# A change to a kernel

A Trainium2 kernel in Tile. Each change is traced through the code before it is run; then its result is given, and at the end why.

## The inputs

From the reference program:

~~~python
D_MODEL = 2048
BATCH = 1
SEQ = 128
DEPTH = 1
DEC_BATCH = 1
DEC_SEQ = 512
PAST_LEN = 128
GRID_W = 64
NORM_EPS = 1e-6
N_MOD = 6
GDN_HEADS = 8
GDN_DK = 128
GDN_DV = 128
GDN_CONV = 3
GDN_CHUNK = 64
MLA_HEADS = 8
MLA_Q_LORA = 512
MLA_KV_LORA = 512
MLA_NOPE = 128
MLA_ROPE = 64
MLA_DV = 128
MLA_QK = MLA_NOPE + MLA_ROPE
ROPE_THETA = 10000.0
Q_BLOCK = 128
D_FF = 5632
FFN_CONV = 3
GDN_QKV_W = GDN_HEADS * (2 * GDN_DK + GDN_DV)
GDN_OUT_W = GDN_HEADS * GDN_DV
MLA_OUT_W = MLA_HEADS * MLA_DV
MIX_W = GDN_OUT_W + MLA_OUT_W
IN_SPLITS = (GDN_QKV_W, GDN_OUT_W, 2 * GDN_HEADS, 2 * GDN_HEADS, MLA_Q_LORA, MLA_KV_LORA, MLA_ROPE)
IN_COLS = GDN_QKV_W + GDN_OUT_W + 4 * GDN_HEADS + MLA_Q_LORA + MLA_KV_LORA + MLA_ROPE
kernel_name = 'hybrid_gdn_mla_prefix_dit_step'
~~~

The reference program's inputs, by name, type and shape:

~~~text
x_prompt: float32 [1, 128, 2048]
x_sample: float32 [1, 512, 2048]
state_gdn: float32 [1, 1, 2, 8, 128, 128]
cache_mla_ckv: float32 [1, 1, 128, 512]
cache_mla_kpe: float32 [1, 1, 128, 64]
c: float32 [1, 2048]
c_ctx: float32 [2048]
w_ada: float32 [1, 2048, 12288]
b_ada: float32 [1, 12288]
norm1_g: float32 [1, 2048]
w_in: float32 [1, 2048, 5216]
gdn_conv_w: float32 [1, 3, 3072]
gdn_a_log: float32 [1, 2, 8]
gdn_dt_bias: float32 [1, 2, 8]
gdn_norm_g: float32 [1, 128]
mla_q_norm_g: float32 [1, 512]
mla_w_q_b: float32 [1, 512, 1536]
mla_kv_norm_g: float32 [1, 512]
mla_w_kv_b: float32 [1, 512, 2048]
w_out: float32 [1, 2048, 2048]
norm2_g: float32 [1, 2048]
w_up: float32 [1, 2048, 11264]
ffn_conv_w: float32 [1, 3, 11264]
ffn_conv_b: float32 [1, 11264]
w_down: float32 [1, 5632, 2048]
final_norm_g: float32 [2048]
~~~

## The kernel

This version passes the check below. Parts that the changes do not touch are left out, as marked.

~~~python
from contextlib import ExitStack
import concourse.bass as bass
import concourse.tile as tile
from concourse import bass_utils, mybir
from concourse._compat import with_exitstack
F32 = mybir.dt.float32
F32R = mybir.dt.float32r
AF = mybir.ActivationFunctionType
ALU = mybir.AluOpType
AX = mybir.AxisListType
PSUM = bass.MemoryType.PSUM
DRAM = bass.MemoryType.DRAM
P = 128
D = 2048
KT = 16
TL = 512
T = 640
H = 8
EPS = 1e-6
NF = 44
C0 = 192
CH = 320
PW = 641
V_BADA, V_N1, V_N2, V_NF = 0, 96, 112, 128
# ... lines 25 to 30 left out
XB = 9
JA = 5
JB = 6
SY = 2
VB = 2
# ... lines 36 to 41 stand in the diff
    act, dve, pool, pe, sp = nc.scalar, nc.vector, nc.gpsimd, nc.tensor, nc.sync
    def blk(b):
        return slice(b * P, b * P + P) if b < 4 else slice(TL + 1, TL + 1 + P)
    const = ctx.enter_context(tc.tile_pool(name="const", bufs=1))
    wp = ctx.enter_context(tc.tile_pool(name="wp", bufs=2))
    psd = ctx.enter_context(tc.tile_pool(name="psd", bufs=1, space=PSUM))
    dram = ctx.enter_context(tc.tile_pool(name="dram", bufs=1, space=DRAM))
    sst = ctx.enter_context(ExitStack())
    pss = sst.enter_context(tc.tile_pool(name="pss", bufs=4, space=PSUM))
    bank_pool = [pss]
    def bank(name):
        return bank_pool[0].tile([P, 512], F32, tag="s", name=name)
# ... lines 54 to 57 left out
    ident = con[:, K_ID:K_ID + P]
    ones = con[:, K_ONE:K_ONE + P]
    epst = const.tile([P, 1], F32, name="epst")
    dve.memset(epst, EPS)
    mod = const.tile([P, 96, 2], F32, name="mod")
# ... lines 63 to 68 stand in the diff
        return vec[:, i:i + n]
    plan = [a["w_in"][p, kg] for p in range(20) for kg in range(4)] + [a["w_in_last"][kg] for kg in range(4)]
    for q2 in range(4):
        plan.append(a["w_qn"][q2])
        if q2 % 2 == 0:
            plan.append(a["w_qr"][q2 // 2])
        plan += [a["w_kn"][q2], a["w_v"][q2]]
    plan += [a["w_out"][p, kg] for p in range(8) for kg in range(4)]
    plan += [a["w_up"][p, kg] for kg in (0, 2, 1, 3) for p in range(2)]
# ... lines 78 to 80 left out
    def w_load(i):
        if i < len(plan) and i not in raws_:
            n = plan[i].shape[-1]
            raws_[i] = (wp.tile([P, 4, 256], F32, tag="wraw", name="wraw"), n)
            sp.dma_start(raws_[i][0][:, :, 0:n], plan[i])
    def split_chunk(raw, n, pl, bufs, on_pool=False):
        hi = pl.tile([P, 4, 256], F32R, tag="whi", name="whi", bufs=bufs)
        act.copy(hi[:, :, 0:n], raw[:, :, 0:n])
        lo = pl.tile([P, 4, 256], F32R, tag="wlo", name="wlo", bufs=bufs)
        (pool if on_pool else dve).tensor_tensor(lo[:, :, 0:n], raw[:, :, 0:n], hi.bitcast(F32)[:, :, 0:n], ALU.subtract)
        return hi, lo
    def w_split(i):
        if i < len(plan) and i not in parts:
            w_load(i)
            parts[i] = split_chunk(*raws_[i], wp, 2, i in pooled)
    def w_next():
# ... lines 97 to 102 left out
        raws_.pop(i, None)
        return parts.pop(i)
    bg = []
    def spawn(gen):
        bg.append([gen, 0])
    fill = {"step": 3.0, "due": 0.0, "gen": None}
    def fill_tick(n=1.0):
        if fill["gen"]:
            fill["due"] += n / fill["step"]
            while fill["due"] >= 1.0:
                fill["due"] -= 1.0
                next(fill["gen"], None)
    def tick():
        fill_tick()
        for e in list(bg):
            if e[1] > 0:
                e[1] -= 1
                continue
# ... lines 121 to 124 left out
    def drain():
        while bg:
            tick()
    def mm3(ps_list, wts, k, col, movs, start, stop):
        hi, lo = wts
        mh, ml = movs
        for n, (w, m) in enumerate(((hi, mh), (hi, ml), (lo, mh))):
            for out, sl in ps_list:
                pe.matmul(out, w[:, k, col:col + P], m[:, sl],
                          start=start and n == 0, stop=stop and n == 2)
    nmm = [0]
    def hi_pass(outs, wts, col, mov, start, ticks=True):
        for k in range(4):
            for n, m in enumerate(mov(k)):
# ... lines 139 to 158 stand in the diff
                before(kg)
            w = w_next()
# ... lines 161 to 173 stand in the diff
    def col_sums(acc):
        ps = ps_pair(0)
        for o, sl in tok_chunks(ps):
            pe.matmul(o, ones, acc[:, sl], start=True, stop=True)
        return ps[:, C0:C0 + T]
    csil = const.tile([P, KT, 2], F32, name="csil")
# ... lines 180 to 192 stand in the diff
                pe.matmul(ps[0:4, 0:256], cond[:, kt, :], lo[:, k, :], start=False, stop=kt == 15)
        m4 = pl.tile([4, 256], F32, name="m4", bufs=2)
        act.copy(m4, ps[0:4, 0:256])
        ps2 = bank("ada_ps2")
        for j in range(2):
            pe.matmul(ps2[:, 2 * j:2 * j + 2], m4[:, j * P:(j + 1) * P], con[0:4, K_COMB:K_COMB + 2],
                      start=True, stop=True)
        dve.tensor_tensor(mod[:, 2 * c:2 * c + 2, :], ps2[:, 0:4].rearrange("p (j c) -> p j c", c=2),
                          v1(V_BADA + 2 * c, 2).unsqueeze(2).broadcast_to([P, 2, 2]), ALU.add)
    def gain(first, vg, c):
# ... lines 203 to 233 stand in the diff
            if k2 == 0:
                acc = pl.tile([P, 2, 256], F32, tag="aacc", name="aacc", bufs=2)
# ... lines 236 to 262 stand in the diff
        dve.tensor_tensor(cond[:, :, 2:4], csil, cond.bitcast(F32)[:, :, 0:2], ALU.subtract)
        xs = xp.tile([P, KT, T], F32, name="xs")
        for c in range(8):
            sp.dma_start(xs[:, 2 * c:2 * c + 2, :], a["x"][:, 2 * c:2 * c + 2, :])
        acc = xp.tile([P, T], F32, name="acc1")
        for kt in range(KT):
            if kt == 0:
                act.activation(acc, xs[:, 0, :], AF.Square)
            else:
                sq = xp.tile([P, T], F32, tag="sq", name="sq", bufs=2)
                act.activation(sq, xs[:, kt, :], AF.Square)
                dve.tensor_tensor(acc, acc, sq, ALU.add)
        rb = xp.tile([P, T], F32, name="rb1")
        rstd_bcast(rb, col_sums(acc), 1.0 / D)
        def first(kg):
# ... lines 278 to 291 stand in the diff
    sp.dma_start(Dm0[:, 0:512], a["masks"])
    cr = {}
    for n, name in enumerate(("gtr", "ltr", "bfr", "bbr", "idr")):
        cr[name] = gp.tile([P, P], F32R, name=name)
        pool.tensor_copy(cr[name], Dm0[:, n * P:(n + 1) * P] if n < 4 else ident)
    raws = []
    for i in range(2):
        r = gz.tile([P, 643], F32, name=f"raw{i}")
        for z in (0, 513, 642):
            pool.memset(r[:, z:z + 1], 0.0)
# ... lines 302 to 313 stand in the diff
    gh = gp.tile([P, 5, 16], F32R, name="gh")
    gl_ = gp.tile([P, 5, 16], F32R, name="gl_")
    beta = gp.tile([P, 5, 16], F32, name="beta")
    eg = gp.tile([P, 5, 16], F32, name="eg")
    neg = gp.tile([P, 5, 16], F32, name="neg")
    edec = gp.tile([P, 5, 16], F32, name="edec")
# ... lines 320 to 330 stand in the diff
        tmp = gp.tile([P, 2, 5, P], F32, name="tmp", tag="Dm")
        tmp = tmp.rearrange("p d b c -> p (d b c)")
        abt = tmp[:, 0:160].rearrange("p (b c) -> p b c", c=32)
        dve.tensor_copy(abt, pt[:, 0:160].rearrange("p (b c) -> p b c", c=32))
        par = tmp[:, 160:192]
        sp.dma_start(par, a["gdn_par"])
        x, e, u, l, g, gc = (tmp[:, 256 + 80 * i:336 + 80 * i].rearrange("p (b c) -> p b c", c=16) for i in range(6))
        dve.tensor_tensor(x, abt[:, :, 0:16], par[:, 16:32].unsqueeze(1).broadcast_to([P, 5, 16]), ALU.add)
        dve.scalar_tensor_tensor(e, x, -1.0, x, ALU.mult, ALU.max)
        act.activation(e, e, AF.Exp, scale=-1.0)
        dve.tensor_scalar(u, e, 1.0, None, ALU.add)
        act.activation(l, u, AF.Ln)
        dve.scalar_tensor_tensor(g, u, -1.0, e, ALU.add, ALU.subtract)
        dve.reciprocal(u, u)
        dve.scalar_tensor_tensor(g, g, -1.0, u, ALU.mult, ALU.mult)
# ... lines 346 to 348 left out
        dve.tensor_scalar(par[:, 0:16], par[:, 0:16], -1.0, None, ALU.mult)
        dve.tensor_tensor(g, l, par[:, 0:16].unsqueeze(1).broadcast_to([P, 5, 16]), ALU.mult)
        act.activation(e, abt[:, :, 16:32], AF.Exp, scale=-1.0)
# ... lines 352 to 354 left out
        dve.tensor_tensor(gl_, g, gh.bitcast(F32), ALU.subtract)
        pc = bank("gc_ps")
# ... lines 357 to 363 left out
        dve.tensor_scalar(neg, eg, -1.0, None, ALU.mult)
        dve.tensor_tensor(edec, pcv[:, 2], gc, ALU.subtract)
        act.activation(edec, edec, AF.Exp)
        act.activation(egl, pcv[:, 2], AF.Exp)
    def gdn(h, st):
        kq = st["kq"]
        hs = (slice(h, h + 1), slice(8 + h, 9 + h))
        def gmask(d):
            msk = con[:, (K_LE, K_GE)[d]:(K_LE, K_GE)[d] + P].unsqueeze(1).broadcast_to([P, 5, P])
            out = []
            for nm, src in (("gmh", gh), ("gml", gl_)):
                gm = gp.tile([P, 5, P], F32R, name=nm)
                pool.tensor_tensor(gm, msk, src.bitcast(F32)[:, :, 8 * d + h].unsqueeze(2).broadcast_to([P, 5, P]),
                                   ALU.mult)
                out.append(gm)
            return out
        gm = gmask(0)
        ktok = gp.tile([P, 5, P], F32, name="ktok", bufs=2)
        pt = bank("kt_ps")
        for b in range(4):
            pe.transpose(pt[:, b * P:(b + 1) * P], kq[:, 0, blk(b)], ident)
        pt2 = bank("kt_ps")
        pe.transpose(pt2[:, 0:P], kq[:, 0, blk(4)], ident)
        act.copy(ktok[:, 0:4, :], pt.rearrange("p (b c) -> p b c", c=P))
        act.copy(ktok[:, 4, :], pt2[:, 0:P])
        yield 1
        sm = gz.tile([P, 8, 5], F32, name="sm", bufs=2)
        st["sm"] = sm
        ss, lnk, rki, rec = sm[:, 0, :], sm[:, 1, :], sm[:, 2, :], sm[:, 3, :]
        for b in range(5):
            jk = gp.tile([P, P], F32, name="jk")
# ... lines 395 to 397 left out
        act.activation(rki, lnk, AF.Exp, scale=0.5)
        dve.reciprocal(rec, ss)
        cc = gp.tile([P, 3, 2, 5], F32, name="cc", bufs=2)
# ... lines 401 to 471 left out
        for lev in (32, 64):
            todo = []
# ... lines 474 to 480 left out
            P1 = gp.tile([P, 2, 5, 64], F32, name="P1")
# ... lines 482 to 494 left out
            if lev == 32:
                for d, pr, sa, sb, tcol in todo:
                    if pr == d:
                        pw = bank("lv_ps")
                        for b in range(5):
                            pe.matmul(pw[sb, b * lev:(b + 1) * lev], W[sb, d, b, sb], P1[sb, d, b, 0:lev],
# ... lines 501 to 504 left out
        while "v" not in st or "IT" not in st:
            yield 1
        IT, vT = st["IT"], st["v"]
        Sh = gp.tile([P, 4, 2, P], F32, name="Sh")
        for d in range(2):
            sp.dma_start(Sh[:, 3 * d, d, :], a["state"][d, h])
        vp = gz.tile([P, 5, P], F32, name="vp")
        pt = bank("vt_ps")
        for b in range(4):
            pe.transpose(pt[:, b * P:(b + 1) * P], vT[:, blk(b)], ident)
        pt2 = bank("vt_ps")
        pe.transpose(pt2[:, 0:P], vT[:, blk(4)], ident)
        act.activation(vp[:, 4, :], pt2[:, 0:P], AF.Copy, scale=rki[:, 4:5])
        for b in (0, 3, 1, 2):
            act.activation(vp[:, b, :], pt[:, b * P:(b + 1) * P], AF.Copy, scale=rki[:, b:b + 1])
        yield 1
        def vnew(bs, r):
            pv = bank("v_ps")
# ... lines 523 to 525 left out
        def scaled(bs, pv, upd):
            vs = gp.tile([P, 2, P], F32, name="vs") if upd else None
            for d in range(2):
                if upd:
                    dve.tensor_scalar(vs[:, d, :], pv[:, d * P:(d + 1) * P], cc[:, 2, d, bs[d]:bs[d] + 1], None,
                                      ALU.mult)
                act.activation(W[:, d, bs[d], :], pv[:, d * P:(d + 1) * P], AF.Copy,
                               scale=cc[:, 0, d, bs[d]:bs[d] + 1])
            return vs
        def s_upd(bs, vs):
            pn = bank("s_ps")
# ... lines 537 to 539 left out
        def outp(b):
            po = bank("o_ps")
            for d in range(2):
                pe.matmul(po[:, 0:P], IT[:, d, b, :], W[:, d, b, :], start=d == 0, stop=d == 1)
            if b < 4:
                pq_ = bank("qs_ps")
                pe.matmul(pq_[:, 0:256], kq[:, 1, blk(b)], Sh[:, b, :, :], start=True, stop=True)
            act.copy(vp[:, b, :], po[:, 0:P])
            if b < 4:
                for d in range(2):
                    dve.scalar_tensor_tensor(vp[:, b, :], pq_[:, d * P:(d + 1) * P], eg[:, b, hs[d]], vp[:, b, :],
                                             ALU.mult, ALU.add)
        def osq(b):
            jk = gp.tile([P, P], F32, name="jk")
# ... lines 554 to 556 left out
        for s in range(4):
            bs = (s, 3 - s)
            pk = bank("ks_ps")
            for d in range(2):
                pe.matmul(pk[:, d * P:(d + 1) * P], kq[:, 0, blk(bs[d])], Sh[:, bs[d], d, :], start=True, stop=True)
            r = gp.tile([P, 2, P], F32, name="r")
            for d in range(2):
                dve.scalar_tensor_tensor(r[:, d, :], pk[:, d * P:(d + 1) * P], neg[:, bs[d], hs[d]],
# ... lines 565 to 571 stand in the diff
            if s == 3:
                for b in (1, 2):
                    outp(b)
            yield SY
            if s == 0:
# ... lines 577 to 585 left out
            if s < 3:
                pn = s_upd(bs, vs)
                for d in range(2):
                    dve.scalar_tensor_tensor(Sh[:, bs[d] + 1 - 2 * d, d, :], Sh[:, bs[d], d, :],
                                             egl[:, bs[d], hs[d]], pn[:, d * P:(d + 1) * P], ALU.mult, ALU.add)
# ... lines 591 to 594 left out
        osq(0)
        osq(3)
        dve.scalar_tensor_tensor(sm[:, 5, :], sm[:, 5, :], 1.0 / P, sm[:, 4, :], ALU.mult, ALU.add)
        act.activation(sm[:, 6, :], sm[:, 5, :], AF.Ln)
        act.activation(sm[:, 7, :], sm[:, 6, :], AF.Exp, scale=-0.5)
# ... lines 600 to 609 stand in the diff
            pe.transpose(pt[:, b * P:(b + 1) * P], vp[:, b, :], ident)
        pt2 = bank("ot_ps")
        pe.transpose(pt2[:, 0:P], vp[:, 4, :], ident)
        dve.scalar_tensor_tensor(mo[:, 0:TL], pt, v1(V_GN), zs[:, 0:TL], ALU.mult, ALU.mult)
        dve.scalar_tensor_tensor(mo[:, TL:T], pt2[:, 0:P], v1(V_GN), zs[:, TL:T], ALU.mult, ALU.mult)
        sp.dma_start(mix_d[h], mo)
    def gdn_q(h, st):
        kq = st["kq"]
        q2 = gz.tile([P, PW], F32, name="q2", tag="mo")
        act.activation(q2, kq[:, 1, :], AF.Square)
        yield 2
        while "D" not in st:
            yield 1
        pq = bank("q_ps")
        for b in range(5):
            pe.matmul(pq[:, b:b + 1], q2[:, blk(b)], ones[:, 0:1], start=True, stop=True)
        dve.tensor_scalar(st["sm"][:, 4, :], pq[:, 0:5], EPS, 128.0 * EPS, ALU.add, ALU.mult)
        IT = gp.tile([P, 2, 5, P], F32, name="IT", bufs=2)
        for bs in ((0, 1, 2, 3), (4,)):
            n = len(bs)
            pg = bank("qk_ps")
# ... lines 631 to 633 left out
            for d in range(2):
                dve.tensor_tensor(IT[:, d, bs[0]:bs[0] + n, :], pg[:, 0:n * P].rearrange("p (b c) -> p b c", c=P),
                                  st["D"][:, d, bs[0]:bs[0] + n, :], ALU.mult)
            yield 1
        st["IT"] = IT
    def lora_rstd(n, acc):
        yield 2
        for s in (slice(0, CH), slice(CH, T)):
# ... lines 642 to 651 stand in the diff
        if what == "misc":
            gates(ps)
            return
        i = int(i)
        if c in "kqv":
            off = {"q": 0, "k": 8, "v": 16}[c] + i
            if c == "k":
                heads[i] = {"kq": gp.tile([P, 2, PW], F32, name="kq", bufs=2)}
            st = heads[i]
            dst = gp.tile([P, PW], F32, name="vT", tag="vT") if c == "v" else st["kq"][:, "kq".index(c), :]
            conv(ps, V_CW + off, 24, dst)
            act.activation(dst, dst, AF.Silu)
            if c == "k":
                spawn(gdn(i, st))
            elif c == "q":
                spawn(gdn_q(i, st))
            else:
# ... lines 669 to 681 stand in the diff
                sq = gz.tile([P, T], F32, name="sqm", tag="mo")
                act.activation(sq, qa, AF.Square)
# ... lines 684 to 693 stand in the diff
    sst.close()
    mst = ctx.enter_context(ExitStack())
    m1 = mst.enter_context(tc.tile_pool(name="m1", bufs=1, side="right"))
    pst = ctx.enter_context(ExitStack())
    psa = pst.enter_context(tc.tile_pool(name="psa", bufs=2, space=PSUM))
# ... lines 699 to 707 left out
    def split(dst_hi, dst_lo, src):
        act.copy(dst_hi, src)
        dve.tensor_tensor(dst_lo, src, dst_hi.bitcast(F32), ALU.subtract)
    qn_hi = m1.tile([P, 4, T], F32R, name="qn_hi")
    qn_lo = m1.tile([P, 4, T], F32R, name="qn_lo")
    kv_hi = m1.tile([P, 4, 768], F32R, name="kv_hi")
    kv_lo = m1.tile([P, 4, 768], F32R, name="kv_lo")
    def lend(tag, n, name):
        size = {"vh": 1536, "vl": 1536, "kh": 768, "qh": T}[tag]
        t = (m1 if tag in ("vh", "vl") else mp).tile([P, size], F32, name=name, tag=tag, bufs=VB if size == 1536 else 3)
# ... lines 718 to 724 stand in the diff
            n = qa[k // 2][:, k % 2, :]
            dve.scalar_tensor_tensor(n, n, v1(vg + k), rb, ALU.mult, ALU.mult)
            for src, dst in slices:
                split(hi[:, k, dst], lo[:, k, dst], n[:, src])
# ... lines 729 to 735 stand in the diff
    hst.close()
    if stop == "in":
        sp.dma_start(dbg("d_mix", (8, P, T)), mix_d[0:8])
        sp.dma_start(dbg("d_qkv", (8, P, T)), qkv_d)
        return
    fill["ps"] = lambda: bank2("ada_ps")
    fill["step"] = 1.0
    mp = mst.enter_context(tc.tile_pool(name="mp", bufs=1))
    krs = mp.tile([P, 768], F32R, name="krs")
    rope = mp.tile([P, 2, TL], F32, name="rope")
    sp.dma_start(rope, a["rope"])
    def roped(out, src, n):
        sw = mp.tile([P, TL], F32, name="sw")
        for p0 in range(0, n, 64):
            act.copy(sw[p0:p0 + 32, :], src[p0 + 32:p0 + 64, 0:TL])
            act.copy(sw[p0 + 32:p0 + 64, :], src[p0:p0 + 32, 0:TL])
        s = slice(0, n)
        dve.tensor_tensor(out[s, 0:TL], src[s, 0:TL], rope[s, 0, :], ALU.mult)
        dve.tensor_tensor(sw[s, :], sw[s, :], rope[s, 1, :], ALU.mult)
        dve.tensor_tensor(out[s, 0:TL], out[s, 0:TL], sw[s, :], ALU.add)
    def kv_cache():
        cck = lend("qh", 512, "cck").rearrange("p (k c) -> p k c", k=4)
        sp.dma_start(cck, a["cache_ckv"])
        split(kv_hi[:, :, TL:T], kv_lo[:, :, TL:T], cck)
    def key_rope():
# ... lines 761 to 763 left out
        sp.dma_start(kr[:, TL:T], a["cache_kpe"])
        roped(kr, kraw, 64)
        act.copy(kr[:, T:768], kraw[:, TL:T])
        act.copy(krs[0:64, :], kr)
        dve.tensor_tensor(krs[64:128, :], kr, krs.bitcast(F32)[0:64, :], ALU.subtract)
    scale = 192.0 ** -0.5
    hd = [dict() for _ in range(H)]
    def qmov(k):
        return qn_hi[:, k, :], qn_lo[:, k, :]
    def p_rope(w, quad, i):
        ps = proj_ps()
        for k in range(4):
            mm3(tok_chunks(ps), w, k, i * P, qmov(k), k == 0, k == 3)
        src = mp.tile([P, T], F32, name="rsrc")
        act.copy(src, ps[:, C0:C0 + T])
        rr = mp.tile([P, T], F32, name="rr")
        roped(rr, src, P)
        act.copy(rr[:, TL:T], src[:, TL:T])
        for e in range(2):
            s = slice(64 * e, 64 * e + 64)
            st_ = mp.tile([P, T], F32R, name="qrs", bufs=5)
            ql = mp.tile([64, T], F32R, name="qrl", bufs=5)
            act.copy(st_[0:64, :], rr[s, :])
            act.copy(st_[64:128, :], rr[s, :])
            dve.tensor_tensor(ql, rr[s, :], st_.bitcast(F32)[s, :], ALU.subtract)
            hd[4 * quad + 2 * i + e]["r"] = (st_, ql)
    def p_q(w, h, i):
        ps = proj_ps()
        for k in range(4):
            mm3(tok_chunks(ps), w, k, i * P, qmov(k), k == 0, k == 3)
        qh = mp.tile([P, T], F32R, name="qh", bufs=3)
        ql = mp.tile([P, T], F32R, name="ql", bufs=3)
        split(qh, ql, ps[:, C0:C0 + T])
        hd[h]["q"] = (qh, ql)
    def p_k(w, h, i):
        ps = proj_ps()
# ... lines 800 to 807 left out
        ps = proj_ps()
# ... lines 809 to 913 left out
    for _ in proj(0):
# ... lines 915 to 943 left out
    nrm = nst.enter_context(tc.tile_pool(name="nrm", bufs=1))
    acc = nrm.tile([P, T], F32, name="acc2")
    def residual(x, ps, t, gate):
        for cc, sl in ((0, slice(0, TL)), (1, slice(TL, T))):
# ... lines 948 to 955 left out
    with tc.tile_pool(name="op", bufs=1) as op:
# ... lines 957 to 986 left out
                sumsq(acc, op.tile([P, T], F32, tag="sq", name="sq3", bufs=2), x, t)
# ... lines 988 to 990 left out
    for _ in fill["gen"]:
        pass
    fill["gen"] = None
    sums = col_sums(acc)
# ... lines 995 to 1000 left out
    bt = [[bp.tile([P, 7, CH], F32R, name=f"b_{q}{j}") for q in ("hi", "lo")] for j in range(8)]
    P1, P2, P3, P4, P5, P6, P7 = 0, 1, 2, 3, 4, 5, 6
# ... lines 1003 to 1007 left out
    raw, us, vs = {}, {}, {}
    def u_load(t, pl=None):
        if t < 2 * NF:
            r1 = wp.tile([P, 4, 256], F32, tag="wraw", name="wraw")
# ... lines 1012 to 1029 left out
    def u_prep(p, g):
# ... lines 1031 to 1035 left out
        src = vs.pop(p) if g == 6 else (raw[t][1], raw[t][0], us.get(t))[g % 3]
        hi = wp.tile([P, 4, 256], F32R, tag="whi", name="whi")
        lo = wp.tile([P, 4, 256], F32R, tag="wlo", name="wlo")
# ... lines 1039 to 1044 left out
    with tc.tile_pool(name="hp2", bufs=1, side="right") as hp2:
        rb = hp2.tile([P, T], F32, name="rb3")
        rstd_bcast(rb, sums, 1.0 / D)
        xt = {}
        def x2_load(n):
            if n < KT:
                kt = (0, 8, 4, 12)[n // 4] + n % 4
                xt[kt] = hp2.tile([P, T], F32, tag="xt", name="x2t", bufs=XB)
                sp.dma_start(xt[kt], x2_d[kt])
        def modulated2(kt):
            x = xt[kt]
            (pool if kt % 2 else dve).tensor_tensor(x, x, rb, ALU.mult)
            for cc, sl in ((0, slice(0, TL)), (1, slice(TL, T))):
                act.activation(x[:, sl], x[:, sl], AF.Identity, scale=mod[:, 64 + kt, cc:cc + 1],
                               bias=mod[:, 48 + kt, cc:cc + 1])
# ... lines 1060 to 1071 left out
        ps = [ps_pair(i) if i < 2 else psf.tile([P, 1024], F32, tag="dn", name="dn") for i in range(4)]
        for n in range(XB - 4):
            x2_load(n)
        for c in range(4):
            j0 = 4 * (c // 2)
            first, second = (P1, P7) if c % 2 == 0 else (P2, P3)
# ... lines 1078 to 1083 left out
            for p in range(2):
                hi, lo = w_next()
# ... lines 1086 to 1095 left out
                        u_load(4, wp.tile([P, 4, 256], F32, tag="wraw", name="wraw"))
# ... lines 1097 to 1103 left out
    cp = ctx.enter_context(tc.tile_pool(name="cp", bufs=1, side="right"))
    wst = ctx.enter_context(ExitStack())
    wx = wst.enter_context(tc.tile_pool(name="wx", bufs=1, side="right"))
    raws = []
# ... lines 1108 to 1133 left out
    def u_mm(p, g, w):
# ... lines 1135 to 1138 left out
        jobs = []
# ... lines 1140 to 1147 left out
    def cols(r):
# ... lines 1149 to 1185 left out
    order = [(b, 4 * s + p, n) for b, (s, grp) in enumerate(blocks) for p in range(4) for n in grp]
# ... lines 1187 to 1190 left out
    def x_pieces(t, tok=slice(0, T)):
        parts = [(xw[t], slice(0, T))] if t in xw else [(xh[t][0], slice(0, CH)), (xh[t][1], slice(CH, T))]
        out = []
        for x, sl in parts:
            lo, hi = max(tok.start, sl.start), min(tok.stop, sl.stop)
# ... lines 1196 to 1202 left out
    def g_load(j, bufs=None):
# ... lines 1204 to 1215 left out
        for n, m, src in ((Q2, 2, b2), (Q1, 2, b1), (Q4, 1, t4), (Q5, 2, t12)):
# ... lines 1217 to 1221 left out
            draw[i] = wp.tile([P, 4, 256], F32, tag="wraw", name="wraw")
# ... lines 1223 to 1233 left out
    def d_prep(u):
# ... lines 1235 to 1237 left out
        hi = wp.tile([P, 4, 256], F32R, tag="whi", name="whi")
        lo = wp.tile([P, 4, 256], F32R, tag="wlo", name="wlo")
        if c == "S":
            h, l = (t.rearrange("p k c -> p (k c)")[:, 0:768] for t in (hi, lo))
            split(h, l, ws.pop(i).rearrange("p n k c -> p (n k c)"))
            hi, lo = (t.rearrange("p n (k c) -> p n k c", k=2) for t in (hi, lo))
# ... lines 1244 to 1250 left out
    def plain(p, w):
        ps = [ps_pair(i) if p % 2 else psf.tile([P, 1024], F32, tag="dn", name="dn") for i in range(2)]
        def mov(k, m):
# ... lines 1254 to 1261 left out
    def d_mm(u, w):
# ... lines 1263 to 1273 left out
        if c == "R":
            jobs = [(q, lambda h, k, r=r, c=c: h[:, r + k, c:c + P]) for q, r, c in
                    ((Q2, 2, 0), (Q1, 0, 0), (Q4, 2, P), (Q7, 0, P))]
        else:
            jobs = [(q, lambda h, k, m=m: h[:, m, k, :]) for m, q in ((2, Q6), (0, Q5), (1, Q3))]
# ... lines 1279 to 1286 left out
    def add(eng, out, x, y, op=ALU.add):
        eng.tensor_tensor(out, x, y, op)
    dt = {}
    def d_post(u, q):
        i, c = units[u]
        b, p, n = order[i]
        if n != blocks[b][1][-1]:
            return
        if c == "W":
            for t, ps in zip((2 * p, 2 * p + 1), q):
                for x, sl in x_pieces(t):
                    act.copy(x, ps[:, C0 + sl.start:C0 + sl.stop])
# ... lines 1299 to 1301 left out
        if c == "R":
            x = cp.tile([P, CH], F32, name="x")
            y = cp.tile([P, CH], F32, name="y")
            dt[p] = (x, y)
            act.copy(x, q[Q1])
            act.copy(y, q[Q7])
            if new:
                add(dve, c11, x, q[Q2])
                add(dve, c21, y, q[Q4], ALU.subtract)
            else:
                add(dve, c11, c11, q[Q2])
                add(dve, c11, c11, q[Q1])
                add(dve, c21, c21, q[Q4], ALU.subtract)
            return
        x, y = dt.pop(p)
# ... lines 1317 to 1331 left out
        if n == 10:
            finish.append(p)
    finish, sq, xres = [], {}, {}
    def residual2(p, half):
        if p == 0:
            sq["acc"] = cp.tile([P, PW], F32, name="ca")[:, 0:T]
        tok = (slice(0, CH), slice(CH, T))[half] if half is not None else slice(0, T)
        for t, xr in zip((2 * p, 2 * p + 1), xres[p]):
            for x, sl, cc in x_parts(t, tok):
                dve.scalar_tensor_tensor(x, x, mod[:, 80 + t, cc:cc + 1], xr[:, sl], ALU.mult, ALU.add)
            if p < 7:
                s2 = sq["acc"] if t == 0 else cp.tile([P, PW], F32, name="cg")[:, 0:T]
            else:
                s2 = sq[t]
            for x, sl in x_pieces(t, tok):
                act.activation(s2[:, sl], x, AF.Square)
            if 0 < t < 14:
                pool.tensor_tensor(sq["acc"], sq["acc"], s2, ALU.add)
    def r_load(p):
        if p < 8:
            xres[p] = [pools["dx"].tile([P, T], F32, tag="graw", name="graw", bufs=4) for _ in range(2)]
            for i in range(2):
# ... lines 1354 to 1360 stand in the diff
            if g in (2, 5):
                u_load(2 * p + g // 3 + 2)
            w2 = u_prep(p, g + 1) if (p, g) != (2, 0) else w_g1
            u_mm(p, g, w)
            w = w2
            if g == 6:
                fill["ps"] = lambda: pq[p, 6][:, 512:1024]
            if g == 6 or g == 4 and p > 2:
                next(fill["gen"], None)
# ... lines 1370 to 1374 left out
    seq = (0, 1, 2, 6, 3, 4, 5)
    for n, g in enumerate(seq):
        if n == 5:
            d_load(0)
        if n < 6:
            w2 = u_prep(p, seq[n + 1])
# ... lines 1381 to 1384 left out
        if n == 5:
            wst.close()
            pools["dx"] = ctx.enter_context(tc.tile_pool(name="dx", bufs=1, side="right"))
# ... lines 1388 to 1391 left out
    xf = [bp.tile([P, 7 * CH], F32, tag=f"b_{q}{j}", name=f"x_{q}{j}") for j in (6, 7) for q in ("hi", "lo")]
    xw.update({t: xf[t // 3][:, t % 3 * T:t % 3 * T + T] for t in range(12)})
    xh.update({t: (x[:, 0:CH], x[:, CH:T]) for t, x in xw.items()})
    xh.update({12 + i: (xf[2 * i][:, 3 * T:7 * CH], xf[2 * i + 1][:, 3 * T:7 * CH]) for i in range(2)})
    for t in (14, 15):
        xw[t] = pools["dx"].tile([P, T], F32, name=f"xw{t}")
        xh[t] = (xw[t][:, 0:CH], xw[t][:, CH:T])
    def g_first(j):
# ... lines 1400 to 1402 left out
        tmp = bp.tile([P, 7 * CH], F32, tag=f"b_hi{2 + j}", name=f"t_hi{2 + j}")
        t12, t4 = tmp[:, 0:T], tmp[:, T:T + CH]
        hi, lo = bs[j]
        split(hi[:, Q1, :], lo[:, Q1, :], b1[:, 0:CH])
        split(*(t[:, Q7, :] for t in bs[4 + j]), b1[:, CH:T])
# ... lines 1408 to 1412 left out
        for n in ((Q7,), (Q4,), (Q5, Q6)):
            src = {Q7: b1[:, CH:T], Q4: t4, Q5: t12}[n[0]]
            split(*(t[:, n[0]:n[-1] + 1, :].rearrange("p n c -> p (n c)") for t in bs[j]), src)
            yield
        bs[2 + j][0] = bp.tile([P, 7, CH], F32R, tag=f"b_hi{2 + j}", name=f"b_hi{2 + j}")
    early = [g_first(j) for j in range(2)]
    for g in early * 2:
# ... lines 1420 to 1422 left out
    def g_steps():
        for g in early:
# ... lines 1425 to 1451 left out
    for u in range(len(units)):
# ... lines 1453 to 1460 left out
        if finish and units[u][1] == "S":
            done = finish.pop(0)
            residual2(done, None)
            r_load(done + 2)
        for _ in range({0: 5, 9: 2}.get(b, 1)):
            next(prep, None)
        if b == 9 and p == 0 and units[u] == (units[u][0], "R") and n == 10:
            for _ in prep:
                pass
# ... lines 1470 to 1472 left out
    for i in range(2):
        sq[14 + i] = raws[i][:, 0:T]
    sums = ps_pair(0)
    rb = cp.tile([P, PW], F32, name="cg")[:, 0:T]
    for half, (o, sl) in enumerate(tok_chunks(sums)):
        residual2(7, half)
        for n, m in enumerate((sq["acc"], sq[14], sq[15])):
            pe.matmul(o, ones, m[:, sl], start=n == 0, stop=n == 2)
        rstd_bcast(rb[:, sl], o, 1.0 / D)
        for kt in range(KT):
            y = xh[kt][half]
            dve.scalar_tensor_tensor(y, y, v1(V_NF + kt), rb[:, sl], ALU.mult, ALU.mult)
            sp.dma_start(a["o_y"][kt][:, sl], y)
def _layout(i):
    import numpy as np
    f = np.float32
    def col(v):
        return np.ascontiguousarray(v, dtype=f).reshape(-1, P).T
    x = np.concatenate([i["x_sample"][0], i["x_prompt"][0]], axis=0)
    out = {"x": x.T.reshape(KT, P, T).transpose(1, 0, 2)}
    out["vecs"] = np.concatenate([
# ... lines 1494 to 1497 left out
    r = np.arange(P)
    t, j = r[:, None], r[None, :]
    big = f(-32768.0)
    comb = np.zeros((P, 2), f)
    comb[[0, 2], 0] = 1
    comb[[1, 3], 1] = 1
    out["consts"] = np.concatenate([np.eye(P), t <= j, t >= j, np.ones((P, P)), comb], axis=1).astype(f)
    out["masks"] = np.concatenate([t > j, t < j, big * (j < t), big * (j > t)], axis=1).astype(f)
    tok = np.arange(TL)
    inv = f(10000.0) ** (-np.arange(16, dtype=f) / f(16))
    ang = np.concatenate([(tok // 64).astype(f)[None, :] * inv[:, None],
                          (tok % 64).astype(f)[None, :] * inv[:, None]], axis=0).astype(f)
    cos, sin = np.cos(ang), np.sin(ang)
    out["rope"] = np.stack([np.concatenate([cos, cos, cos, cos], 0), np.concatenate([-sin, sin, -sin, sin], 0)], 1)
    out["gdn_par"] = np.broadcast_to(np.concatenate([i["gdn_a_log"].reshape(-1), i["gdn_dt_bias"].reshape(-1)]), (P, 32))
    out["state"] = i["state_gdn"][0, 0]
    out["cache_ckv"] = i["cache_mla_ckv"][0, 0].T.reshape(4, P, P).transpose(1, 0, 2)
    out["cache_kpe"] = i["cache_mla_kpe"][0, 0].T
    def pairs(w, nk=4):
        k, n = w.shape
        return w.reshape(k // (P * nk), nk, P, n // 256, 256).transpose(3, 0, 2, 1, 4)
    w = i["w_ada"][0]
# ... lines 1520 to 1530 stand in the diff
    wq = i["mla_w_q_b"][0].reshape(512, H, 192)
    out["w_qn"] = pairs(wq[:, :, :P].reshape(512, 1024))[:, 0]
    out["w_qr"] = pairs(wq[:, :, P:].reshape(512, 512))[:, 0]
    wk = i["mla_w_kv_b"][0].reshape(512, H, 256)
# ... lines 1535 to 1540 left out
    return {k: np.ascontiguousarray(v, dtype=f) for k, v in out.items()}
_OUTS = {"o_y": (KT, P, T), "o_state": (2, H, P, P), "o_ckv": (4, P, P), "o_kpe": (64, P)}
# ... lines 1543 to 1551 left out
def kernel(**inputs):
    import numpy as np
    from concourse.bass_utils import run_bass_kernel_spmd as _run
    arrays = _layout({k: np.asarray(v) for k, v in inputs.items()})
# ... lines 1556 to 1559 left out
    y, state, ckv, kpe = (r.results[0][f"out_{i}_dram"] for i in range(4))
    y = y.reshape(D, T).T
    return (y[None, TL:], y[None, :TL], state[None, None],
            ckv.reshape(512, P).T[None, None], kpe.T[None, None])
~~~

## The check

Each version is built for the chip and then run in the instruction-level simulator with its race detector on. The run must end, and the outputs must be finite and agree with the reference within bounds. A version can fail by a data race, a semaphore race, a deadlock, NaN or inf, wrong values, a read of memory that it has not written, or a refusal by the build. The simulator fills memory that was never written with NaN and refuses most reads of bytes that still belong to an earlier tile. Tile gives a tile its slot at its first write; tiles of one tag take their slots in the order in which the code first writes them, while other ready work may be reordered; a deadlock over slots is found when the kernel is built.

## Change 1, to the kernel above

~~~diff
--- before.py
+++ after.py
@@ -36,6 +36,12 @@
 PM = 2
 FW = 1.6
 FM = 0.25
+NE = 2
+TK = 12
+MI = 4
+NSP = 8
+DK = (2,)
+SH = 2.0
 @with_exitstack
 def step_kernel(ctx: ExitStack, tc: tile.TileContext, a, dbg=None, stop=None):
     nc = tc.nc
@@ -63,6 +69,7 @@
     mix_d = dram.tile([KT, P, T], F32, name="mix_d")
     qkv_d = dram.tile([8, P, T], F32, name="qkv_d")
     x2_d = dram.tile([KT, P, T], F32, name="x2_d")
+    z_d = dram.tile([8, P, T], F32, name="z_d")
     g_d = dram.tile([NF, P, T], F32, name="g_d")
     kpe_d = dram.tile([64, T], F32, name="kpe_d")
     def v1(i, n=1):
@@ -139,20 +146,20 @@
                 for o, sl in outs:
                     pe.matmul(o, wts[0][:, k, col:col + P], m[:, sl], start=start and k + n == 0, stop=False)
                     nmm[0] += 1
-                    if ticks and nmm[0] % 12 == 0:
+                    if ticks and nmm[0] % TK == 0:
                         tick()
     def lo_pass(outs, wts, col, mov, stop, ticks=True):
         for k in range(4):
             for o, sl in outs:
                 pe.matmul(o, wts[1][:, k, col:col + P], mov(k)[0][:, sl], start=False, stop=stop and k == 3)
                 nmm[0] += 1
-                if ticks and nmm[0] % 12 == 0:
+                if ticks and nmm[0] % TK == 0:
                     tick()
     def ps_pair(i):
         return psd.tile([P, 1024], F32, tag=f"mm{i % 2}", name=f"mm{i % 2}")
-    def tok_chunks(ps):
-        return [(ps[:, C0:TL], slice(0, CH)), (ps[:, TL:C0 + T], slice(CH, T))]
-    def dense(movs, sink, ntile=2, before=None, alloc=None):
+    def tok_chunks(ps, ext=0):
+        return [(ps[:, C0:TL], slice(0, CH)), (ps[:, TL:C0 + T + ext], slice(CH, T + ext))]
+    def dense(movs, sink, ntile=2, before=None, alloc=None, ext=0):
         ps = [(alloc or ps_pair)(i) for i in range(ntile)]
         for kg in range(4):
             if before:
@@ -161,13 +168,13 @@
             def mov(k):
                 return movs(4 * kg + k)
             for i in range(ntile):
-                hi_pass(tok_chunks(ps[i]), w, i * P, mov, kg == 0)
+                hi_pass(tok_chunks(ps[i], ext), w, i * P, mov, kg == 0)
                 if kg == 3:
-                    lo_pass(tok_chunks(ps[i]), w, i * P, mov, True)
+                    lo_pass(tok_chunks(ps[i], ext), w, i * P, mov, True)
                     sink(i, ps[i])
             if kg < 3:
                 for i in range(ntile):
-                    lo_pass(tok_chunks(ps[i]), w, i * P, mov, False)
+                    lo_pass(tok_chunks(ps[i], ext), w, i * P, mov, False)
     def rstd_bcast(out, ps, inv):
         act.activation(out, ps, AF.Ln, scale=inv, bias=epst)
         act.activation(out, out, AF.Exp, scale=-0.5)
@@ -180,13 +187,18 @@
     act.activation(csil.rearrange("p k c -> p c k"),
                    v1(V_COND, 32).rearrange("p (c k) -> p c k", c=2), AF.Silu)
     def ada_load(c, kg, pl):
-        raw = pl.tile([P, 4, 256], F32, tag="wraw", name="araw", bufs=4)
+        raw = pl.tile([P, 4, 256], F32, tag="wraw", name="araw", bufs=3)
         sp.dma_start(raw, a["w_ada"][c, kg])
         return raw
     def ada(c, cond, pl):
         ps = bank("ada_ps")
         for kg in range(4):
-            hi, lo = split_chunk(ada_load(c, kg, pl), 256, pl, 3)
+            raw = ada_load(c, kg, pl)
+            if kg in DK:
+                for k in range(4):
+                    pe.matmul(ps[0:2, 0:256], csil[:, kg * 4 + k, :], raw[:, k, :], start=False, stop=False)
+                continue
+            hi, lo = split_chunk(raw, 256, pl, 3)
             for k in range(4):
                 kt = kg * 4 + k
                 pe.matmul(ps[0:4, 0:256], cond[:, kt, :], hi[:, k, :], start=kt == 0, stop=False)
@@ -203,31 +215,26 @@
         s = slice(first + 2 * c, first + 2 * c + 2)
         g = v1(vg + 2 * c, 2).unsqueeze(2).broadcast_to([P, 2, 2])
         dve.scalar_tensor_tensor(mod[:, s, :], mod[:, s, :], 1.0, g, ALU.add, ALU.mult)
-    def modulated(x, rb, hi, lo, kt, shift, scale, v):
+    def modulated(x, rb, hi, lo, kt, scale, v):
         for cc, sl in ((0, slice(0, TL)), (1, slice(TL, T))):
-            gs = mod[:, scale + kt, cc:cc + 1]
-            sh = mod[:, shift + kt, cc:cc + 1]
-            dve.scalar_tensor_tensor(v[:, sl], x[:, kt, sl], gs, rb[:, sl], ALU.mult, ALU.mult)
-            act.activation(hi[:, kt, sl], v[:, sl], AF.Identity, bias=sh)
-            dve.scalar_tensor_tensor(lo[:, kt, sl], v[:, sl], sh, hi.bitcast(F32)[:, kt, sl], ALU.add, ALU.subtract)
-    def ada_fill(pl, g0, g1):
-        seq = [(g, k2) for g in range(g0, g1) for k2 in range(8)]
+            dve.scalar_tensor_tensor(v[:, sl], x[:, kt, sl], mod[:, scale + kt, cc:cc + 1], rb[:, sl],
+                                     ALU.mult, ALU.mult)
+        act.copy(hi[:, kt, 0:T], v)
+        dve.tensor_tensor(lo[:, kt, 0:T], v, hi.bitcast(F32)[:, kt, 0:T], ALU.subtract)
+    def gemv_fill(pl, jobs):
+        seq = [(n, k2) for n in range(len(jobs)) for k2 in range(8)]
         loaded = {}
         def load(n):
             if n < len(seq):
                 loaded[n] = pl.tile([P, 2, 256], F32, tag="araw", name="araw", bufs=2)
-                sp.dma_start(loaded[n], a["w_ada2"][seq[n][0], seq[n][1]])
-        def finish(g, acc):
+                sp.dma_start(loaded[n], jobs[seq[n][0]][0](seq[n][1]))
+        def finish(n, acc):
             ps = fill["ps"]()
             for j in range(2):
                 for c in range(2):
                     pe.matmul(ps[:, 2 * j + c:2 * j + c + 1], acc[:, c, j * P:(j + 1) * P], ones[:, 0:1],
                               start=True, stop=True)
-            t0 = 32 + 2 * g
-            dve.tensor_tensor(mod[:, t0:t0 + 2, :], ps[:, 0:4].rearrange("p (j c) -> p j c", c=2),
-                              v1(V_BADA + t0, 2).unsqueeze(2).broadcast_to([P, 2, 2]), ALU.add)
-            if 16 <= g < 24:
-                gain(64, V_N2, g - 16)
+            jobs[n][2](ps[:, 0:4].rearrange("p (j c) -> p j c", c=2))
         load(0)
         for n, (g, k2) in enumerate(seq):
             load(n + 1)
@@ -236,27 +243,38 @@
             raw = loaded.pop(n)
             for c in range(2):
                 for k in range(2):
-                    s = csil[:, 2 * k2 + k, c:c + 1]
+                    s = jobs[g][1][:, 2 * k2 + k, c:c + 1]
                     if k2 + k == 0:
                         dve.tensor_scalar(acc[:, c, :], raw[:, k, :], s, None, ALU.mult)
                     else:
                         dve.scalar_tensor_tensor(acc[:, c, :], raw[:, k, :], s, acc[:, c, :], ALU.mult, ALU.add)
             yield
-            if k2 == 3 and g > g0:
+            if k2 == 3 and g > 0:
                 finish(g - 1, prev)
             if k2 == 7:
                 prev = acc
         for _ in range(4):
             yield
-        finish(g1 - 1, prev)
+        finish(len(jobs) - 1, prev)
+    def ada_job(src, t0, vg=None):
+        def out(sums):
+            dve.tensor_tensor(mod[:, t0:t0 + 2, :], sums,
+                              v1(V_BADA + t0, 2).unsqueeze(2).broadcast_to([P, 2, 2]), ALU.add)
+            if vg is not None:
+                gain(64, vg, (t0 - 64) // 2)
+        return src, csil, out
+    def ada_jobs(g0, g1):
+        return [ada_job(lambda k2, g=g: a["w_ada2"][g, k2], 32 + 2 * g, V_N2 if 16 <= g < 24 else None)
+                for g in range(g0, g1)]
     hst = ctx.enter_context(ExitStack())
     gst = ctx.enter_context(ExitStack())
     hp = hst.enter_context(tc.tile_pool(name="hp", bufs=1))
-    h_hi = hp.tile([P, KT, T], F32R, name="h_hi")
-    h_lo = hp.tile([P, KT, T], F32R, name="h_lo")
+    h_hi = hp.tile([P, KT, T + 2], F32R, name="h_hi")
+    h_lo = hp.tile([P, KT, T + 2], F32R, name="h_lo")
+    zb = hp.tile([P, 2 * NE, 2], F32, name="zb")
     def hmov(kt):
         return h_hi[:, kt, :], h_lo[:, kt, :]
-    ps0 = {}
+    fill["ps"] = lambda: bank("ada_ps")
     with tc.tile_pool(name="xp", bufs=1, side="right") as xp:
         cond = xp.tile([P, KT, 4], F32R, name="cond")
         dve.tensor_copy(cond[:, :, 0:2], csil)
@@ -278,14 +296,41 @@
             for j in (2 * kg, 2 * kg + 1):
                 ada(8 + j, cond, xp)
                 gain(16, V_N1, j)
-                ada(j, cond, xp)
                 for kt in (2 * j, 2 * j + 1):
                     v = xp.tile([P, T], F32, tag="sq", name="v", bufs=2)
-                    modulated(xs, rb, h_hi, h_lo, kt, 0, 16, v)
-        dense(hmov, lambda i, ps: ps0.update({i: ps}), before=first)
+                    modulated(xs, rb, h_hi, h_lo, kt, 16, v)
+        def early(p):
+            def sink(i, ps):
+                zr = xp.tile([P, T], F32, tag="sq", name="zr", bufs=2)
+                act.copy(zr, ps[:, C0:C0 + T])
+                sp.dma_start(z_d[2 * p + i], zr)
+            return sink
+        dense(hmov, early(0), before=first)
+        fill["step"] = SH
+        fill["gen"] = None if NSP == 8 else gemv_fill(xp, [ada_job(lambda k2, c=c: a["w_ada"][c, k2 // 2][:, 2 * (k2 % 2):2 * (k2 % 2) + 2, :],
+                                             2 * c) for c in range(NSP, 8)])
+        todo = list(range(NSP))
+        slots = 4 * (NE - 1)
+        for p in range(1, NE):
+            def shift(kg):
+                n = 4 * (p - 1) + kg
+                while todo and (NSP - len(todo)) * slots <= n * NSP:
+                    ada(todo.pop(0), cond, xp)
+            dense(hmov, early(p), before=shift)
+        for _ in fill["gen"] or ():
+            pass
+        dve.tensor_copy(h_hi[:, :, T:T + 2], mod[:, 0:KT, :])
+        dve.tensor_tensor(h_lo[:, :, T:T + 2], mod[:, 0:KT, :], h_hi.bitcast(F32)[:, :, T:T + 2], ALU.subtract)
     fst = ctx.enter_context(ExitStack())
-    fill["gen"] = ada_fill(fst.enter_context(tc.tile_pool(name="fpool", bufs=1, side="right")), 0, 24)
-    fill["ps"] = lambda: bank("ada_ps")
+    zdone = [0]
+    def z_job(p):
+        def out(sums):
+            dve.tensor_copy(zb[:, 2 * p:2 * p + 2, :], sums)
+            zdone[0] = 2 * p + 2
+        return lambda k2: a["w_in"][p, k2 // 2][:, 2 * (k2 % 2):2 * (k2 % 2) + 2, :], mod[:, 0:KT, :], out
+    fill["step"] = 3.0
+    fill["gen"] = gemv_fill(fst.enter_context(tc.tile_pool(name="fpool", bufs=1, side="right")),
+                            [z_job(p) for p in range(NE)] + ada_jobs(0, 24))
     gz = hst.enter_context(tc.tile_pool(name="gz", bufs=1))
     gp = gst.enter_context(tc.tile_pool(name="gp", bufs=1, side="right"))
     Dm0 = gp.tile([P, 2, 5, P], F32, name="Dm0", tag="Dm").rearrange("p d b c -> p (d b c)")
@@ -302,12 +347,17 @@
         raws.append(r)
     Tt = gp.tile([P, 10, 64], F32, name="Tt")
     pool.memset(Tt, 0.0)
+    lacc = [gz.tile([P, T], F32, name="lacc"), raws[1][:, 0:T]]
     nconv = [0]
+    def biased(func, lat, ctx_, ps, rows=slice(0, P)):
+        b = gz.tile([P, 2], F32, name="b", bufs=4)
+        dve.tensor_copy(b[rows], ps[rows, C0 + T:C0 + T + 2])
+        act.activation(lat, ps[rows, C0:C0 + TL], func, bias=b[rows, 0:1])
+        act.activation(ctx_, ps[rows, C0 + TL:C0 + T], func, bias=b[rows, 1:2])
     def conv(ps, w, stride, dst):
         raw = raws[nconv[0] % 2]
         nconv[0] += 1
-        act.copy(raw[:, 1:513], ps[:, C0:C0 + TL])
-        act.copy(raw[:, 514:642], ps[:, C0 + TL:C0 + T])
+        biased(AF.Identity, raw[:, 1:513], raw[:, 514:642], ps)
         act.activation(dst, raw[:, 1:642], AF.Copy, scale=v1(w + stride))
         dve.scalar_tensor_tensor(dst, raw[:, 0:641], v1(w), dst, ALU.mult, ALU.add)
         dve.scalar_tensor_tensor(dst, raw[:, 2:643], v1(w + 2 * stride), dst, ALU.mult, ALU.add)
@@ -320,11 +370,11 @@
     egl = gp.tile([P, 5, 16], F32, name="egl")
     def gates(ps):
         kpe = gz.tile([64, T], F32, name="kpe", tag="mo")
-        act.copy(kpe, ps[0:64, C0:C0 + T])
+        biased(AF.Identity, kpe[:, 0:TL], kpe[:, TL:T], ps, slice(0, 64))
         sp.dma_start(a["o_kpe"], kpe[:, TL:T])
         sp.dma_start(kpe_d, kpe)
         ab = gp.tile([P, PW], F32, name="ab", tag="vT")
-        act.copy(ab[64:96, 0:T], ps[64:96, C0:C0 + T])
+        biased(AF.Identity, ab[64:96, 0:TL], ab[64:96, TL:T], ps, slice(64, 96))
         pt = bank("ab_ps")
         for b in range(5):
             pe.transpose(pt[:, b * 32:(b + 1) * 32], ab[64:96, b * P:(b + 1) * P], con[64:96, 64:96])
@@ -565,7 +615,7 @@
                                          vp[:, bs[d], :], ALU.mult, ALU.add)
             if s == 0:
                 pn = s_upd((4, 4), vs)
-                sf = gp.tile([P, 2, P], F32, name="sf")
+                sf = gp.tile([P, 2, P], F32, name="sf", tag="P1")
                 act.copy(sf, pn[:, 0:256].rearrange("p (d c) -> p d c", c=P))
                 for d in range(2):
                     sp.dma_start(a["o_state"][d, h], sf[:, d, :])
@@ -600,10 +650,19 @@
         for b in range(5):
             dve.tensor_scalar(vp[:, b, :], vp[:, b, :], sm[:, 7, b:b + 1], None, ALU.mult)
         st["normed"] = True
-        while "z" not in st:
-            yield 1
-        yield 2
-        zs = st["z"]
+        if h < 2 * NE:
+            while zdone[0] <= h:
+                yield 1
+            zs = gz.tile([P, T], F32, name="zs", tag="zs", bufs=2)
+            sp.dma_start(zs, z_d[h])
+            yield 2
+            for cc, sl in ((0, slice(0, TL)), (1, slice(TL, T))):
+                act.activation(zs[:, sl], zs[:, sl], AF.Silu, bias=zb[:, h, cc:cc + 1])
+        else:
+            while "z" not in st:
+                yield 1
+            yield 2
+            zs = st["z"]
         mo = gz.tile([P, T], F32, name="mo")
         pt = bank("ot_ps")
         for b in range(4):
@@ -642,10 +701,14 @@
             ps = bank("l_ps")
             pe.matmul(ps[:, 0:CH], ones, acc[:, s], start=True, stop=True)
             rstd_bcast(acc[:, s], ps[:, 0:CH], 1.0 / 512)
-    order = ["misc"]
+    order = [f"z{h}" for h in range(2 * NE)] + ["misc"]
     for h in range(H):
-        order += [f"k{h}", f"q{h}", f"v{h}", f"z{h}"]
-    order[-1:] = [f"m{i}" for i in range(8)] + order[-1:]
+        order += [f"k{h}", f"q{h}", f"v{h}"]
+        if h < MI:
+            order.append(f"m{h}")
+        elif 2 * NE <= h < H - 1:
+            order.append(f"z{h}")
+    order += [f"m{i}" for i in range(MI, 8)] + [f"z{H - 1}"]
     heads = {}
     def sink(what, ps):
         c, i = what[0], what[1:]
@@ -669,13 +732,13 @@
                 st["v"] = dst
         elif c == "z":
             zs = gz.tile([P, T], F32, name="zs", tag="zs", bufs=2)
-            act.activation(zs, ps[:, C0:C0 + T], AF.Silu)
+            biased(AF.Silu, zs[:, 0:TL], zs[:, TL:T], ps)
             heads[i]["z"] = zs
         else:
             qa = gz.tile([P, T], F32, name="qa", tag="zs", bufs=2)
-            act.copy(qa, ps[:, C0:C0 + T])
+            biased(AF.Identity, qa[:, 0:TL], qa[:, TL:T], ps)
             sp.dma_start(qkv_d[i], qa)
-            acc = raws[i // 4][:, 0:T]
+            acc = lacc[i // 4]
             if i % 4 == 0:
                 act.activation(acc, qa, AF.Square)
             else:
@@ -684,10 +747,8 @@
                 dve.tensor_tensor(acc, acc, sq, ALU.add)
             if i % 4 == 3:
                 spawn(lora_rstd(i // 4, acc))
-    for i in range(2):
-        sink(order[i], ps0[i])
-    for p in range(1, 20):
-        dense(hmov, lambda i, ps: sink(order[2 * p + i], ps))
+    for p in range(NE, 20):
+        dense(hmov, lambda i, ps: sink(order[2 * p + i], ps), ext=2)
     while not heads[H - 1].get("normed"):
         tick()
     gst.close()
@@ -718,7 +779,7 @@
         return t[:, 0:n]
     def lora_norm(first, vg, hi, lo, slices, extra=None):
         qa = [lend(tag, 2 * T, "qa").rearrange("p (k t) -> p k t", t=T) for tag in ("vh", "vl")]
-        rb = raws[first // 4][:, 0:T]
+        rb = lacc[first // 4]
         for n in range(2):
             sp.dma_start(qa[n], qkv_d[first + 2 * n:first + 2 * n + 2].rearrange("k p t -> p k t"))
         for k in range(4):
@@ -729,7 +790,7 @@
             if extra:
                 extra(k, n)
     lora_norm(0, V_QN, qn_hi, qn_lo, [(slice(0, T), slice(0, T))])
-    dense(hmov, lambda i, ps: sink(order[40], ps), 1)
+    dense(hmov, lambda i, ps: sink(order[40], ps), 1, ext=2)
     drain()
     lora_norm(4, V_KVN, kv_hi, kv_lo, [(slice(0, TL), slice(0, TL)), (slice(TL, T), slice(T, 768))],
               lambda k, n: sp.dma_start(a["o_ckv"][k], n[:, TL:T]))
@@ -1354,7 +1415,7 @@
                 sp.dma_start(xres[p][i], x2_d[2 * p + i])
     plain_post(0)
     plain_post(1)
-    fill["gen"] = ada_fill(wst.enter_context(tc.tile_pool(name="fp2", bufs=1, side="right")), 24, 32)
+    fill["gen"] = gemv_fill(wst.enter_context(tc.tile_pool(name="fp2", bufs=1, side="right")), ada_jobs(24, 32))
     u_load(5)
     for p in range(2, NF - 1):
         for g in range(7):
@@ -1520,11 +1581,16 @@
     out["w_ada"] = pairs(w[:, :4096])
     out["w_ada2"] = pairs(w[:, 4096:], 2)
     w = i["w_in"][0]
-    cols = [w[:, 5152:5216], w[:, 4096:4128], np.zeros((D, 32), f)]
+    z, m = (lambda n: w[:, 3072 + n * P:3072 + n * P + P]), (lambda n: w[:, 4128 + n * P:4128 + n * P + P])
+    cols = [z(h) for h in range(2 * NE)] + [w[:, 5152:5216], w[:, 4096:4128], np.zeros((D, 32), f)]
     for h in range(H):
-        for base in (1024, 0, 2048, 3072):
+        for base in (1024, 0, 2048):
             cols.append(w[:, base + h * P:base + (h + 1) * P])
-    cols[-1:] = [w[:, 4128:5152]] + cols[-1:]
+        if h < MI:
+            cols.append(m(h))
+        elif 2 * NE <= h < H - 1:
+            cols.append(z(h))
+    cols += [m(n) for n in range(MI, 8)] + [z(H - 1)]
     w = np.concatenate(cols, axis=1)
     out["w_in"] = pairs(w[:, :5120])
     out["w_in_last"] = w[:, 5120:].reshape(4, 4, P, P).transpose(0, 2, 1, 3)
~~~

### Trace

1. The diff in order.
 - Constants `NE = 2`, `TK = 12`, `MI = 4`, `NSP = 8`, `DK = (2,)`, `SH = 2.0`.
 - `z_d`, a DRAM tile [8, P, T].
 - `hi_pass`/`lo_pass` tick on `TK`; `tok_chunks` and `dense` take `ext`, widening the second PSUM half by `ext` columns.
 - `ada_load` goes from 4 to 3 slots of tag `wraw` in `xp`; `ada` feeds chunk `kg` 2 as plain F32 into rows 0:2.
 - `modulated` drops the shift; `ada_fill` becomes `gemv_fill` over a job list.
 - `h_hi`/`h_lo` become T + 2 wide; `zb` is new.
 - `first` no longer runs `ada(j, ...)`; `early` stores raw z tiles; `shift` runs the shift chunks; then columns T:T+2 are filled from `mod`.
 - `lacc` and `biased` are new; `conv`, `gates`, z and m sinks use `biased`.
 - `sf` shares tag `P1`; the tail of `gdn` reloads z from `z_d` for h below 4.
 - `order` and the `w_in` columns are rearranged; the projection loop starts at `NE` with `ext=2`; `lora_norm` uses `lacc`; `fp2` uses `ada_jobs(24, 32)`.

2. Constants and tick. `TK` equals the old literal 12, so tick spacing is unchanged. `fill["gen"]` is None in the `xp` phase because `NSP == 8`, and `fill_tick` tests `if fill["gen"]:`. `bg` is empty there, since the first `spawn` comes from a k sink. Closed.

3. `ext`. With `ext=2` the second half is `ps[:, 512:834]` against moving columns 320:642, both 322 wide, inside the second bank of the 1024-column tile. `biased` reads columns 832:834, which are inside that range. Sizes agree.

4. `ada` with `DK`. Does the plain chunk break the accumulation? `kg` 0 starts at `kt == 0` on rows 0:4. At `kg` 2 the matmul writes rows 0:2 with `start=False`, the same quadrant and columns 0:256. The Trainium skill's PSUM page says such a write adds where the bit is set, and the bits were set by `kg` 0 and 1. `csil` is [P, 2] per `kt` and carries the full F32 condition, so rows 2:4, the residual rows, need nothing from that chunk. `kg` 3 ends with `kt == 15`. Both matmul operands are F32. The group is sound.

5. `modulated` and `first`. For each `j` from 0 to 7 over `kg` 0..3, `ada(8 + j)` writes `mod[:, 16 + 2j : 18 + 2j, :]`, `gain(16, V_N1, j)` scales it, and two `kt` rows of `h_hi`/`h_lo` 0:T are written. `dense(hmov, early(0), before=first)` then reads only columns 0:320 and 320:640, so columns 640:642 need not exist yet. `first` now leaves `mod[:, 0:16, :]` unwritten; the removed `ada(j, cond, xp)` was its writer.

6. Who writes `mod[:, 0:16, :]` now? Only `shift`, by `ada(todo.pop(0), cond, xp)`, where chunk c writes `mod[:, 2c:2c+2, :]`. `todo = list(range(8))`. `slots = 4 * (NE - 1)` is 4, and `range(1, NE)` holds only p = 1, so n is `kg`, 0 to 3. With c chunks already popped, the test is 4c <= 8n, that is c <= 2n.
 - n = 0: c = 0 passes and chunk 0 runs; c = 1 gives 4 <= 0, which stops.
 - n = 1: c = 1 gives 4 <= 8, c = 2 gives 8 <= 8; chunks 1 and 2 run; c = 3 gives 12 <= 8, which stops.
 - n = 2: 12 <= 16 and 16 <= 16; chunks 3 and 4 run; 20 <= 16 stops.
 - n = 3: 20 <= 24 and 24 <= 24; chunks 5 and 6 run; c = 7 gives 28 <= 24, which stops.
 Seven pops occur. `todo` still holds chunk 7 when `dense` returns.

7. Is chunk 7 run anywhere else? `for _ in fill["gen"] or (): pass` iterates an empty tuple, because `fill["gen"]` is None with `NSP == 8`; the generator would cover `range(NSP, 8)`, which is empty. No later line pops `todo`. `ada_jobs` writes from t0 = 32 upward, and `z_job` writes `zb`. `gain` writes from 16 or 64. The allocation `mod = const.tile([P, 96, 2], F32, name="mod")` is followed by no memset in the printed lines; the `memset` just above fills `epst` only. So `mod[:, 14:16, :]` has no writer.

8. First reader. `dve.tensor_copy(h_hi[:, :, T:T + 2], mod[:, 0:KT, :])` reads `kt` 0 to 15, rows 14 and 15 included. Those four floats per partition were never written. The next line subtracts from the same rows into `h_lo`. The read happens on every schedule, since no missing wait is involved. Downstream, every `ext=2` projection would contract over `kt` 14 and 15, and `z_job` would multiply by `mod[:, 0:KT, :]` too, so every `biased` call would depend on them.

9. Remaining places. `order` has 4 + 1 + 24 + 4 (m0..m3) + 3 (z4..z6) + 4 + 1 = 41 names, and `cols` repeats the sequence, so `order[40]` is z7 and the last block matches. `lacc[1]` is `raws[1]`, first used by m4, after the v7 conv; the conv use is over in code order and Tile orders the rest.

10. z path. `z_d[2 * p + i]` is written for heads 0 to 3 and read in `gdn` for h below 4. `zdone` reaches 2 after job 0 and 4 after job 1, and `zdone[0] <= h` waits on it at trace time before `zb[:, h]` is read. The dependency on `z_d` is Tile's to track. `sf` under tag `P1` is [P, 2, 128] F32, smaller than [P, 2, 5, 64], and its use in the recurrence comes after the level loop. No fault seen.

11. Weighing. The decisive place is the unwritten `mod[:, 14:16, :]`, certain on any schedule and met at the tail of the `xp` block, before any projection that uses it. The simulator's NaN fill would also make this visible as NaN, but the root and first event is the read of memory nobody wrote. The forecast is a failure at that copy.

Verdict before the run: it reads memory that it has not written, or goes out of bounds (chance of passing: 4 in 100).

### Result

The version read memory that it had not written, or went out of bounds.

~~~text
RuntimeError: Attempt to read data for sbuf tensor mod_75 (id: 9) accessed memory that's partially uninitialized
~~~

## Trying a fix

Steps 6 to 8 found this fault: the message's `mod_75` is the const tile `mod`, partly unwritten because chunk 7 stays in `todo`. A repair must pop all `NSP` chunks inside the dense passes; correcting the quota in `shift` does so and keeps the work spread.

~~~diff
--- before.py
+++ after.py
@@ -315,5 +315,5 @@
             def shift(kg):
                 n = 4 * (p - 1) + kg
-                while todo and (NSP - len(todo)) * slots <= n * NSP:
+                while todo and (NSP - len(todo)) * slots < (n + 1) * NSP:
                     ada(todo.pop(0), cond, xp)
             dense(hmov, early(p), before=shift)
~~~

With `slots` 4 and `NSP` 8 the test becomes c < 2(n + 1), so two chunks run at each of the four `kg` values and `todo` is empty before `mod[:, 0:KT, :]` is copied. No tile is added and no space total changes. The risk is a second fault that the first one hid: the bias columns or the reloaded z tiles, neither of which has run yet. Chance of passing: 77 in 100.

The patched version passed the check.

The run confirms that the quota cures the fault; the patched version was not run on a chip. It adds no ordering and gives up no part of the change. "must pop all `NSP` chunks inside the dense passes" is too strict: a loop after them, before the copy, would also serve. "No tile is added" holds for slots only, since chunk 7 brings its own tiles under tags already in use. No second place shows the slip.

## Why change 1 failed

The rule is the check's own: memory must be written before it is read. Before the change the removed `ada(j, cond, xp)` wrote all of `mod[:, 0:16, :]`, since `first` ran it for all eight j. The message names no instruction; the copy into `h_hi` is likely the one, as the first printed read of those rows.

By the code, a chip would take whatever bytes SBUF held there as the shift of channel tiles 14 and 15, and they would enter the bias of every input projection.

The trace in hindsight. The forecast was right. Step 6 decided it, by running the `while` test for n = 0 to 3 and counting "Seven pops occur"; the recount gives the same seven. Step 7 ruled out the empty generator and later writers, and step 8 reached the copy. The result confirms that a read of `mod` met unwritten bytes. The patched version, which adds only chunk 7 to the chunks run, settles the doubt whether any left-out line filled those rows; step 7 rested on printed lines there. Its pass also supports the PSUM accumulation of step 4 and the orders of steps 9 and 10.

To carry over. When a change spreads a work list over loop trips by a proportional test, run the test on the last trip and count what remains in the list. The rule, from the code: the test must have admitted every item by the end of the last trip, or something after the loop must finish the list before its results are read.
